# A change to a kernel

A Trainium2 kernel in raw Bass. Each change is traced through the code before it is run; then its result is given, and at the end why.

## The inputs

From the reference program:

~~~python
D_MODEL = 1024
BATCH = 1
SEQ = 512
DEPTH = 2
N_MIXERS = 4
D_FF = 2816
NORM_EPS = 1e-6
N_SUBLAYERS = 3
N_ADA = 3 * N_SUBLAYERS
POOL_WINDOWS = (2, 4, 8, 16)
POOL_GROUP = D_MODEL // len(POOL_WINDOWS)
POOL_MAX_W = max(POOL_WINDOWS)
FOX_HEADS = 16
FOX_HEAD_DIM = D_MODEL // FOX_HEADS
FOX_BLOCK = 128
S5_GROUP = 16
S5_GROUPS = D_MODEL // S5_GROUP
S5_STATE = 64
S5_DT_MIN = 1e-3
S5_DT_MAX = 1e-1
CONV_WIDTH = 3
LAYERS_PER_MIXER = tuple(len(range(m, DEPTH, N_MIXERS)) for m in range(N_MIXERS))
HEAD_DIM = 64
A_HEADS = 8
B_HEADS = 4
DILATED_CONFIGS = ((128, 1), (512, 4), (2048, 16))
MAX_WINDOW = 2048
Q_BLOCK = 128
A_WIDTH = A_HEADS * HEAD_DIM
B_QK_WIDTH = B_HEADS * 2 * HEAD_DIM
B_V_WIDTH = B_HEADS * 2 * HEAD_DIM
ATTN_IN = 3 * A_WIDTH + 2 * B_QK_WIDTH + B_V_WIDTH
ATTN_OUT = A_WIDTH + B_V_WIDTH
ATTN_SPLITS = (A_WIDTH, 2 * A_WIDTH, 3 * A_WIDTH, 3 * A_WIDTH + B_QK_WIDTH, 3 * A_WIDTH + 2 * B_QK_WIDTH)
LRU_WIDTH = D_MODEL
LRU_BLOCKS = 8
def setup_inputs(seed=0):
    out = dict(first_inputs(seed))
    for name, value in second_inputs(seed + 1).items():
        if name != "x":
            out[name + "_2"] = value
    return out
def setup_inputs(seed=0):
    import zlib
    import numpy as np
    out = dict(_drawn_inputs(seed))
    spreads = {}
    factors = {'norm_g': 3.893,
     'pool_scale': 3.228,
     'fox_q_gain': 8.0,
     'fox_k_gain': 8.0,
     'attn_norm_2': 3.626,
     'a_q_norm_2': 32.708,
     'a_k_norm_2': 40.372,
     'b_q_norm_2': 7.292,
     'b_k_norm_2': 7.352,
     'b_sub_norm_2': 157.857,
     'b_lam_q1_2': 32.448,
     'b_lam_k1_2': 200.0,
     'rec_norm_2': 20.439,
     'rec_conv_b_2': 13.783,
     'rec_gate_a_b_2': 58.646,
     'rec_gate_x_b_2': 57.278,
     'ffn_norm_2': 18.45,
     'ffn_conv_b_2': 31.924}
    for name, (base, spread) in spreads.items():
        noise = np.random.default_rng([zlib.crc32(name.encode()), seed]).standard_normal(out[name].shape)
        drawn = base * np.exp(spread * noise) if base else spread * noise
        out[name] = __import__('jax').numpy.asarray(drawn.astype(out[name].dtype))
    for name, factor in factors.items():
        out[name] = (out[name] * factor).astype(out[name].dtype)
    return out
~~~

## The kernel

This version passes the check below. Parts that the changes do not touch are left out, as marked.

~~~python
from contextlib import ExitStack, nullcontext
import numpy as np
import concourse.bass as bass
from concourse import mybir
F32, F32R, BF16, I32 = mybir.dt.float32, mybir.dt.float32r, mybir.dt.bfloat16, mybir.dt.int32
ALU = mybir.AluOpType
ACT = mybir.ActivationFunctionType
S, D, KT = 512, 1024, 8
DFF, FFN2 = 2816, 3072
NSUB = 6
ADA = 3 * D
EPS = 1e-6
RING = 4
HEADS, HD = 16, 64
MASKED = -1e30
RSQRT_SEED = float(0x5F3759DF)
SEG = [0, 128, 384, 768, 1280]
PAIRS = HEADS // 2
# ... lines 19 to 26 left out
COMBINED = 4
FINISHED = {True: (1, 2, 3, 4, 5, 6, 7, 8), False: (1, 2, 3, 5, 4, 6, 7, 8)}
SUM_SLOT = 3
# ... lines 30 to 63 left out
def make_plan(upto=None):
    seq = [("start", {})]
    for s in range(NSUB):
# ... lines 67 to 69 left out
        elif s == 4:
            seq += [("attproj", dict(fox=True)), ("attend", dict(fox=True)), ("project", dict(gate=s, src="attend"))]
        else:
            seq.append(("ffn", dict(gate=s, conv=None, halves=[(6, 12), (5, 10)])))
    seq += [("norm", dict(s=None, gain="attn_norm", gcol=0)), ("attproj", dict(fox=False)),
            ("attend", dict(fox=False)), ("project", dict(gate=None, src="attend")),
# ... lines 76 to 84 left out
    plan = []
    for i, (kind, f) in enumerate(seq):
        normed = i + 1 < len(seq) and seq[i + 1][0] == "norm"
        full = FULL_TILES[kind] if normed else 4
        st = dict(f, kind=kind, full=full, **at)
        plan.append(st)
        add = dict.fromkeys(at, 0)
        if kind == "norm":
            st["full"] = plan[-2]["full"]
# ... lines 94 to 113 left out
        elif kind == "attend":
# ... lines 115 to 123 left out
    for st, after in zip(plan, plan[1:] + [None]):
        st["next"] = after if after is not None and after["kind"] == "norm" else None
    return plan, at["c"]
def chunks_to(nt, t):
    return ((t + 1) * nt + 7) // 8
def build(nc, A, out, upto=None):
    plan, NCH = make_plan(upto)
    ctx = ExitStack()
    with ctx:
        def sb(name, shape, dt=F32, at=None):
            return (at or ctx).enter_context(nc.sbuf_tensor(name, shape, dt))
        def sem(name):
            return ctx.enter_context(nc.semaphore(name))
# ... lines 137 to 139 left out
        X = sb("X", [128, KT, S])
        HH = sb("HH", [128, KT, S], F32R)
        HL = sb("HL", [128, KT, S], F32R)
        with ExitStack() as hidden:
            AH = sb("AH", [128, 12, S], F32R, hidden)
            AL = sb("AL", [128, 12, S], F32R, hidden)
        arena = sb("arena", [128, 12 * 1024])
        with ExitStack() as squares:
            SH = sb("SH", [128, 4, S], F32R, squares)
            SL = sb("SL", [128, 4, S], F32R, squares)
        acc = sb("acc", [128, 2, ADA])
        piece = sb("piece", [128, 1536])
        with ExitStack() as temps:
            WK = sb("WK", [128, 4, S], F32, temps)
            SG = sb("SG", [128, 2, S], F32, temps)
            PR = sb("PR", [128, 2, S], F32, temps)
            HT = sb("HT", [128, 2, S], F32, temps)
# ... lines 157 to 161 left out
        ident = sb("ident", [128, 128])
# ... lines 163 to 165 left out
        ones = sb("ones", [128, 128])
        bones = sb("bones", [128, 128])
        bonesr = sb("bonesr", [128, 128], F32R)
        mod = sb("mod", [128, NSUB, 24])
        st4 = sb("st4", [128, 6, 4])
        sp4 = sb("sp4", [128, 8, KT])
        lam = sb("lam", [128, 8])
        gains = sb("gains", [128, 8])
        NM = sb("NM", [128, 4, 4])
# ... lines 175 to 180 stand in the diff
        KB = arena[:, 4096:8192].rearrange("p (k t) -> p k t", k=KT)
        VB = arena[:, 8192:12288].rearrange("p (k c) -> p k c", k=4)
        XIN = QB.rearrange("p k t -> p (k t)").rearrange("p (a c) -> p a c", a=4)
        ROOT0 = WK[:, 3, :]
        SH0 = HT[:, 1, :]
        ADA0 = arena[:, 4096:12288].rearrange("p (a c) -> p a c", a=8)
        condb = acc[:, 1, 0:1024]
        cond_row = PR[0:1, :, :].rearrange("p a c -> p (a c)")
        ada_tiles = [acc[:, 1, 1024:2048], acc[:, 1, 2048:3072], piece[:, 0:1024]]
        accf = acc[:, :, :].rearrange("p a c -> p (a c)")
        SP_ = accf[:, 0:5120].rearrange("p (s c) -> p s c", s=4)
        OT = accf[:, 5120:6144].rearrange("p (s q w) -> p s q w", s=2, q=4)
        OT_flat = lambda pair: OT[:, pair % 2, :, :].rearrange("p q w -> p (q w)")
# ... lines 194 to 214 left out
        def plain(fox, i):
            return fox or i >= COMBINED
        def tile_of(fox, i):
            return i if fox else SECOND[i]
        def before(pair, a, b):
            n = min(max(pair - PAIRS, 0), COMBINED)
            return a * (pair - n) + b * n
        def t_rounds(fox, i):
            return T_FIRST if fox else T_PLAIN if plain(fox, i) else T_COMBINED
# ... lines 224 to 229 stand in the diff
        bias_in = [sem(f"bias_in{i}") for i in range(4)]
        hi_done, lo_done, chunk_used, bank_free = (sem(n) for n in (
            "hi_done", "lo_done", "chunk_used", "bank_free"))
        ident_in, cond_in, mods_in, rest_in, bands_in = (sem(n) for n in (
            "ident_in", "cond_in", "mods_in", "rest_in", "bands_in"))
        x_in = [sem(f"x_in{i}") for i in range(2)]
        ones_done, identb_done, bonesr_done, first_squares, x_copied, root_kept = (sem(n) for n in (
            "ones_done", "identb_done", "bonesr_done", "first_squares", "x_copied", "root_kept"))
        x_copied_vec, x_copied_late = (sem(n) for n in ("x_copied_vec", "x_copied_late"))
        cond_wide, cond_done, ada0_step, ada_step = (sem(n) for n in (
            "cond_wide", "cond_done", "ada0_step", "ada_step"))
        xt_done, x_ready, sq_ready, sq_added, sq_used, mean_ready = (sem(n) for n in (
            "xt_done", "x_ready", "sq_ready", "sq_added", "sq_used", "mean_ready"))
        tile_done = sem("tile_done")
        seed_ready, root_ready, rb_ready = (sem(n) for n in (
            "seed_ready", "root_ready", "rb_ready"))
        ht_done, hh_done, h_ready, vec_step, act_step = (sem(n) for n in (
            "ht_done", "hh_done", "h_ready", "vec_step", "act_step"))
        gate_act, act_hi, a_ready, conv_base, tap_done, prod = (sem(n) for n in (
            "gate_act", "act_hi", "a_ready", "conv_base", "tap_done", "prod"))
        qk_square, qk_stat, qk_var, qk_root, qk_done, v_half = (sem(n) for n in (
            "qk_square", "qk_stat", "qk_var", "qk_root", "qk_done", "v_half"))
        qk_hi, qk_lo, f_read = (sem(n) for n in ("qk_hi", "qk_lo", "f_read"))
        f_neg, f_exp, f_log, cum_done, cum_out = (sem(n) for n in (
            "f_neg", "f_exp", "f_log", "cum_done", "cum_out"))
        score_done, s_ready, p_ready, tr_done, pt_act, pt_vec = (sem(n) for n in (
# ... lines 256 to 263 stand in the diff
        mixed, mixed_all, pooled = (sem(n) for n in ("mixed", "mixed_all", "pooled"))
        rc_base, rc_tap, rc_conv, rc_hi, rc_ready = (sem(n) for n in (
            "rc_base", "rc_tap", "rc_conv", "rc_hi", "rc_ready"))
        gate_used, gates_done, tanh_done, exp_done, t_read, root_done = (sem(n) for n in (
            "gate_used", "gates_done", "tanh_done", "exp_done", "t_read", "root_done"))
        ix_done, y_done, gelu_ready, y_prod, y_hi = (sem(n) for n in (
            "ix_done", "y_done", "gelu_ready", "y_prod", "y_hi"))
        out_rows, out_vec, out_act, out_done = (sem(n) for n in (
            "out_rows", "out_vec", "out_act", "out_done"))
# ... lines 273 to 291 left out
        def _(sp):
            x_rows = A["x"].rearrange("b (a p) c -> p (b a) c", p=128)
            nmod = COL["pscale"]
            sp.dma_start(ident[:, :], A["ident"]).then_inc(ident_in, 16)
            sp.dma_start(cond_row, A["params"][0:1, NCOL + NBAND:]).then_inc(cond_in, 16)
            for i in range(2):
                sp.dma_start(XIN[:, :, 512 * i:512 * i + 512], x_rows[:, :, 512 * i:512 * i + 512]).then_inc(x_in[i], 16)
            sp.dma_start(par[:, 0:nmod], A["params"][:, 0:nmod]).then_inc(mods_in, 16)
            def load(c, slot):
                sp.dma_start(raw[:, slot, :], A["stream"][c, :, :]).then_inc(raw_full[slot], 16)
            def load_ada0(k):
                for m in (2 * k, 2 * k + 1):
                    if m >= 8:
                        sp.wait_ge(ada0_step, m - 7)
                    j = k if m % 2 else 8 + k
                    sp.dma_start(ADA0[:, m % 8, :], A["stream"][NCH + j, :, :]).then_inc(ada0_in[m % 8], 16)
            load_ada0(0)
            load(0, 0)
            load(1, 1)
            load_ada0(1)
            load_ada0(2)
            load(2, 2)
            load_ada0(3)
            load(3, 3)
            for k in range(4, KT):
                load_ada0(k)
                sp.wait_ge(lo_done, k - 3)
                load(k, k - 4)
                if k == 4:
                    sp.dma_start(par[:, nmod:NCOL], A["params"][:, nmod:NCOL]).then_inc(rest_in, 16)
# ... lines 322 to 336 stand in the diff
            for a in range(4):
                sp.wait_ge(out_vec, a + 1)
                sp.dma_start(rows[:, a, 512:D], XOUT[:, a, 512:D]).then_inc(out_done, 16)
            sp.wait_ge(out_done, 80)
        @block.gpsimd
        def _(pl):
            steps = [0]
            def pool_link(ins):
                steps[0] += 1
# ... lines 346 to 349 left out
            for m, (s, j) in enumerate(ADA_ORDER):
                if m >= ADA_RING:
                    pl.wait_ge(ada_step, m + 1 - ADA_RING)
                pl.dma_start(ada_tiles[m % ADA_RING], A["stream"][NCH + s * NADA + j, :, :]).then_inc(ada_in[m % ADA_RING], 16)
            for st in plan:
                if st["kind"] == "attend":
                    if st["fox"]:
                        pl.wait_ge(rest_in, 48)
                        pl.wait_ge(cum_done, 1)
                        for qt in range(4):
                            pl.dma_start(negcum[:, SEG[qt]:SEG[qt + 1]], HT[0:HEADS, 0, 0:128 * (qt + 1)]).then_inc(cum_out, 16)
                        pl.wait_ge(cum_out, 64)
                    for i in range(PAIRS):
# ... lines 363 to 367 left out
                        for u in range(2):
                            h, slot = 2 * tile_of(st["fox"], i) + u, 2 * (pair % 2) + u
                            if st["fox"]:
                                pl.dma_start(TB[slot], negcum[h:h + 1, :].broadcast_to((128, SEG[4]))).then_inc(bias_in[slot], 16)
                            else:
                                table = h if h < 8 else 8 + (h - 8) // 2
                                pl.dma_start(TB[slot], A["alibi"][table, :, :]).then_inc(bias_in[slot], 16)
                        for u in range(2) if st["fox"] else ():
                            slot = 2 * (pair % 2) + u
                            pl.wait_ge(bias_in[slot], 16 * (i // 2 + 1))
                            for qt in range(4):
                                diagonal = TB[slot][:, SEG[qt + 1] - 128:SEG[qt + 1]]
                                ins = pl.tensor_tensor(diagonal, diagonal, maskf[:, :], ALU.add)
                            ins.then_inc(bias_masked, 1)
                        if not st["fox"] and i >= COMBINED:
                            k = i - COMBINED
                            v, y, t = pst[:, 0, :], RS[:, k % 2, :], pst[:, 1, :]
                            pl.wait_ge(sub_summed, 4 * k + 4)
# ... lines 386 to 410 left out
        def _(act):
            at = dict(split=0)
            F = nc.scalar.activation
            def split(c, dc=0):
# ... lines 415 to 418 left out
                F(wh[:, r, :], raw[:, r, :], ACT.Copy).then_inc(hi_done, 1)
            def split_until(n):
                while at["split"] < min(n, NCH):
# ... lines 422 to 427 left out
            F(identb[:, :], ident[:, :], ACT.Copy).then_inc(identb_done, 1)
# ... lines 429 to 432 left out
            def late_constants():
                act.wait_ge(rest_in, 48)
                F(bonesr[:, :], bones[:, :], ACT.Copy).then_inc(bonesr_done, 1)
# ... lines 436 to 439 left out
            def x_copy(k):
                act.wait_ge(xt_done, k + 1)
                F(X[:, k, :], PS[k // 4][:, k % 4, :], ACT.Copy).then_inc(x_copied if k < 4 else x_copied_late, 1)
# ... lines 443 to 445 left out
            def square(nm, k, h=None):
# ... lines 447 to 453 left out
                slot = (i - 1) % 3 if i >= 1 and k else SUM_SLOT
                F(WK[:, slot, cols(h)], X[:, k, cols(h)], ACT.Square).then_inc(sq_ready, 1)
# ... lines 456 to 459 left out
            def h_hi(nm, j):
# ... lines 461 to 468 left out
                else:
                    F(HH[:, k, cols(h)], src, ACT.Copy).then_inc(hh_done, 1)
# ... lines 471 to 499 left out
            def pair_exp(pair, i, rounds):
                n = 0
                for rnd, qts in enumerate(ROUNDS):
                    for u in range(2):
                        for qt in qts:
# ... lines 505 to 507 left out
                            slot = 2 * (pair % 2) + u
                            act.wait_ge(s_ready, 8 * pair + n)
                            if n == 1 and pair >= 2:
                                act.wait_ge(rz_ready, pair - 1)
                            seg = SP_[:, slot, SEG[qt]:SEG[qt + 1]]
                            F(seg, seg, ACT.Exp, bias=NM[:, slot, qt:qt + 1], scale=-1.0,
                              accum_out=Z[:, slot, qt:qt + 1]).then_inc(p_ready, 1)
            def hidden_group(st, e, g, c_end, cv, j, dt, it):
# ... lines 516 to 534 left out
                F(dst, PR[:, :, :], ACT.Copy).then_inc(act_hi, 1)
            for st in plan:
                kind, c, g = st["kind"], st["c"], st["g"]
                if kind == "norm":
                    m = st["m"]
                    if m == 0:
# ... lines 541 to 544 left out
                        F(ROOT0.rearrange("p (h t) -> p h t", h=2), root_bank(PS[0], None), ACT.Copy).then_inc(root_kept, 1)
# ... lines 546 to 567 left out
                elif kind == "ffn":
                    e, cv, j = st["e"], st["cv"], 0
                    c_last = c + sum(4 * ng + nt for ng, nt in st["halves"])
                    for ng, nt in st["halves"]:
                        pairs = ng // 2
                        if st is plan[2] and c == st["c"]:
# ... lines 574 to 582 left out
                        with act.Fori(0, pairs) if pairs else nullcontext(0) as it:
# ... lines 584 to 595 left out
                        if st is plan[2] and c < c_last - nt:
# ... lines 597 to 604 left out
                elif kind == "poolmix":
                    for part in range(2):
                        act.wait_ge(chunk_used, c + part + 1)
                        F(ZT[:, 0:2, 512 * part:512 * part + 512], PS[(g + part) % 2][:, 0:2, :], ACT.Copy).then_inc(mixed, 1)
# ... lines 609 to 615 left out
                elif kind == "attproj":
                    def square_hi(idx, t):
                        act.wait_ge(qk_square, idx + 1)
                        F(SH[:, t, :], WK[:, t, :], ACT.Copy).then_inc(qk_hi, 1)
                    for i in range(4):
# ... lines 621 to 633 left out
                        for t in range(4):
                            F(dst[:, t, :], PS[g % 2][:, t, :], ACT.Copy).then_inc(act_step, 1)
# ... lines 636 to 650 left out
                        c, g = c_end, g + 1
                    split_until(c + 4 + RING)
                    pair_exp(st["a"] // 2, 0, (0, 1))
                    split_until(c + 7 + RING)
                    pair_exp(st["a"] // 2, 0, (2,))
                    act.wait_ge(chunk_used, c + 8)
                    F(VB[:, 2:4, 512:1024], PS[(g + 1) % 2][:, 2:4, :], ACT.Copy).then_inc(v_half, 1)
                elif kind == "attend":
                    p0, fox = st["a"] // 2, st["fox"]
# ... lines 660 to 672 stand in the diff
                        if 1 <= i <= PAIRS:
                            b = p0 + i - 1
                            if b >= 1:
                                act.wait_ge(pv_done, b)
                            m = 0
                            for r, (bank, mine) in enumerate(t_rounds(fox, i - 1)):
                                n = min(4, 10 * (1 + plain(fox, i - 1)) - m)
                                if mine:
                                    act.wait_ge(tr_done, before(b, 5, 3) + r + 1)
                                    F(PTS[:, m:m + n, :], attend_bank(bank, g)[:, 0:128 * n], ACT.Copy).then_inc(pt_act, 1)
                                m += n
                        if 1 <= i < PAIRS:
                            pair_exp(p0 + i, i, (2,))
                        if 2 <= i <= PAIRS + 1:
                            b = p0 + i - 2
                            act.wait_ge(pv_read, b + 1)
                            if plain(fox, i - 2):
                                F(HH[:, tile_of(fox, i - 2), :], OT_flat(b), ACT.Copy).then_inc(o_hi, 1)
                            else:
                                if i >= 3:
                                    act.wait_ge(sub_summed, 4 * (i - 2))
                                if i >= 4:
                                    act.wait_ge(sub_root, i - 3)
                                for qt in range(4):
                                    F(SQ_JUNK[:, qt, :], OT[:, b % 2, qt, :], ACT.Square, accum_out=SZ[:, b % 2, qt:qt + 1])\
                                        .then_inc(sub_summed, 1)
                elif kind == "rec":
# ... lines 700 to 704 left out
                    def rec_hi(t):
                        act.wait_ge(rc_conv, t + 1)
                        F(AH[:, t, :], WK[:, t % 4, :], ACT.Copy).then_inc(rc_hi, 1)
# ... lines 708 to 726 left out
                    def bank_read(done, n, order):
                        act.wait_ge(done, n)
# ... lines 729 to 741 left out
                    def y_high(t):
                        act.wait_ge(y_prod, t + 1)
                        F(HH[:, t, :], gelu_at(t // 4)[:, t % 4, :], ACT.Copy).then_inc(y_hi, 1)
# ... lines 745 to 790 left out
                elif kind == "finish":
                    act.wait_ge(xt_done, KT + 2)
                    for a in range(4):
                        F(XOUT[:, a, 512:D], PS[g % 2][:, a, :], ACT.Copy).then_inc(out_act, 1)
# ... lines 795 to 805 left out
        def _(dve):
# ... lines 807 to 812 left out
            def split(c, dc=0):
                r = c % RING
                dve.wait_ge(hi_done, dc + (c + 1))
                TT(wl[:, r, :], raw[:, r, :], wh[:, r, :].bitcast(F32), ALU.subtract).then_inc(lo_done, 1)
# ... lines 817 to 820 left out
            def rsqrt(y, v, t, last=None):
                link(TS(y.bitcast(I32), v.bitcast(I32), -0.5, RSQRT_SEED, ALU.mult, ALU.add))
                for i in range(3):
# ... lines 824 to 826 left out
                    if i == 2 and last is not None:
                        ins.then_inc(last, 1)
# ... lines 829 to 1033 left out
            def pair_scores(pair, i, fox, g, rounds):
                if 0 in rounds and i >= 2:
                    dve.wait_ge(tr_done, before(pair - 1, 5, 3))
                for rnd, qts in enumerate(ROUNDS):
                    for u in range(2) if rnd in rounds else ():
                        slot = 2 * (pair % 2) + u
                        if rnd == 0 and fox:
                            dve.wait_ge(bias_masked, 2 * pair + u + 1)
                        elif rnd == 0:
                            dve.wait_ge(bias_in[slot], 16 * (4 + i // 2 + 1))
                        dve.wait_ge(score_done, 6 * pair + 2 * rnd + u + 1)
                        for qt in qts:
                            w, o = 128 * (qt + 1), (128 if qt == 2 else 0)
                            nc.vector.tensor_tensor_reduce(
                                SP_[:, slot, SEG[qt]:SEG[qt + 1]], attend_bank(u + 2 * (rnd == 1), g)[:, o:o + w],
                                TB[slot][:, SEG[qt]:SEG[qt + 1]], -1.0, 3e38,
                                ALU.add, ALU.min, NM[:, slot, qt:qt + 1]).then_inc(s_ready, 1)
            def pair_sums(pair, i, fox):
                slot = 2 * (pair % 2)
                dve.wait_ge(p_ready, 8 * pair + 8)
                if plain(fox, i):
                    nc.vector.reciprocal(rz[:, slot:slot + 2, :], Z[:, slot:slot + 2, :]).then_inc(rz_ready, 1)
                    return
                link(nc.vector.reciprocal(rz[:, slot:slot + 2, :], Z[:, slot:slot + 2, :]))
                link(TS(rz[:, slot + 1, :], rz[:, slot + 1, :], lam[:, 5:6], None, ALU.mult))
                TT(rz[:, slot + 1, :], rz[:, slot + 1, :], Z[:, slot, :], ALU.mult).then_inc(rz_ready, 1)
                dve.wait_ge(rz_ready, pair + 1)
                for qt in (3, 2, 1, 0):
                    first, second = (SP_[:, slot + u, SEG[qt]:SEG[qt + 1]] for u in range(2))
                    STT(first, second, rz[:, slot + 1, qt:qt + 1], first, ALU.mult, ALU.add).then_inc(combined, 1)
# ... lines 1064 to 1087 left out
            for st in plan:
# ... lines 1089 to 1147 left out
                elif kind == "ffn":
# ... lines 1149 to 1152 left out
                    for ng, nt in st["halves"]:
                        if ada:
                            paired = st is plan[2] and c == st["c"]
# ... lines 1156 to 1162 left out
                            for u in range(2 if paired else 0, ng):
                                for i in range(4):
                                    split_until(c + RING + 1 + i)
                                    n = (2 if i < 3 else 1) if st is plan[2] else 1 if i < 3 else 2
# ... lines 1167 to 1173 left out
                        with dve.Fori(0, pairs) if pairs else nullcontext(0) as it:
# ... lines 1175 to 1218 left out
                elif kind == "attproj":
                    for i in range(4):
                        c += 4
                        if st["fox"] and i == 0:
# ... lines 1223 to 1235 left out
                            nc.vector.tensor_tensor_scan(HT[0:HEADS, 0, :], ones[0:HEADS, 0:1].broadcast_to((HEADS, S)), p,
# ... lines 1237 to 1260 left out
                    split_until(c + 4 + RING)
                    pair_scores(st["a"] // 2, 0, st["fox"], g + 2, (0, 1))
                    split_until(c + 7 + RING)
                    pair_scores(st["a"] // 2, 0, st["fox"], g + 2, (2,))
                    dve.wait_ge(chunk_used, c + 8)
                    nc.vector.tensor_copy(VB[:, 0:2, 512:1024], PS[(g + 1) % 2][:, 0:2, :]).then_inc(v_half, 1)
                    dve.wait_ge(v_half, 2 if st["fox"] else 4)
                    dve.sem_inc(bank_free, 1)
# ... lines 1269 to 1288 stand in the diff
                                    dve.wait_ge(o_turned, i - 3)
                                TT(OT[:, b % 2, :, :], attend_bank(6, g).rearrange("p (q w) -> p q w", q=4),
                                   rz[:, 2 * (b % 2), :].unsqueeze(2).broadcast_to((128, 4, 128)), ALU.mult)\
                                    .then_inc(pv_read, 1)
                        if 1 <= i < PAIRS:
                            pair_scores(p0 + i, i, fox, g, (2,))
                        if 3 <= i and not plain(fox, i - 3):
                            b = p0 + i - 3
                            ot = OT[:, b % 2, :, :]
                            dve.wait_ge(sub_root, i - 3 + 1)
                            TT(ot, ot, RS[:, b % 2, :].unsqueeze(2).broadcast_to((128, 4, 128)), ALU.mult)\
                                .then_inc(sub_normed, 1)
                        if 4 <= i < 4 + COMBINED and not fox:
                            k = SECOND[i - 4]
                            dve.wait_ge(o_hi, p0 + FINISHED[fox][i - 4])
                            STT(HL[:, k, :], attend_bank(TURN_BANK, g), gains[:, 6:7], HH[:, k, :].bitcast(F32),
                                ALU.mult, ALU.subtract).then_inc(o_ready, 1)
                        if 1 <= i <= PAIRS:
                            b = p0 + i - 1
# ... lines 1308 to 1310 left out
                            for r, (bank, on_act) in enumerate(t_rounds(fox, i - 1)):
                                n = min(4, 10 * (1 + plain(fox, i - 1)) - m)
                                if not on_act:
                                    dve.wait_ge(tr_done, before(b, 5, 3) + r + 1)
                                    nc.vector.tensor_copy(PTS[:, m:m + n, :], attend_bank(bank, g)[:, 0:128 * n])\
                                        .then_inc(pt_vec, 1)
                                m += n
                        if 2 <= i <= PAIRS + 1 and plain(fox, i - 2):
                            k = tile_of(fox, i - 2)
                            dve.wait_ge(o_hi, p0 + FINISHED[fox][i - 2])
                            TT(HL[:, k, :], OT_flat(p0 + i - 2), HH[:, k, :].bitcast(F32), ALU.subtract)\
                                .then_inc(o_ready if i - 2 < KT - 1 else bank_free, 1)
                elif kind == "rec":
                    c0 = c
                    def y_lo(t):
                        dve.wait_ge(y_hi, t + 1)
                        TT(HL[:, t, :], gelu_at(t // 4)[:, t % 4, :], HH[:, t, :].bitcast(F32), ALU.subtract)\
                            .then_inc(o_ready, 1)
                    def rec_tap(t, tap):
# ... lines 1330 to 1334 left out
                        y = WK[:, t % 4, sh:S]
                        STT(y, PS[(g0 + t // 4) % 2][:, t % 4, 0:S - sh], par[:, col:col + 1], y, ALU.mult, ALU.add)\
# ... lines 1337 to 1414 left out
        def _(pe):
            MM = nc.tensor.matmul
            def unit(c, half, g, operands, first, last, dc=0, swap=False, lo_after=None, signal=None, after_halves=False):
                r = c % RING
                if half == 0:
                    pe.wait_ge(lo_done, dc + (c + 1))
# ... lines 1421 to 1429 left out
                else:
                    for j in range(4):
# ... lines 1432 to 1437 left out
                        for i, (l, x) in enumerate(trio):
                            mm = MM(PS[g % 2][:, j, :], l, x, start=(first and i == 0), stop=(last and i == 2),
                                    skip_group_check=after_halves)
# ... lines 1441 to 1462 left out
            def halved_units(c, g, nm, inserts, skip_after):
                ps, m = PS[g % 2], nm["m"]
                for h in range(2):
                    for k in range(m):
                        cc, at_ = c + k // 2 + (k > skip_after), nm["h"] + h * m + k + 1
                        if k % 2 == 0:
                            pe.wait_ge(lo_done, cc + 1)
                        hh, hl = HH[:, k, cols(h)], HL[:, k, cols(h)]
                        first = h == 0 and k == 0
# ... lines 1472 to 1497 left out
            def keep_busy(g, n):
                for _ in range(n):
                    MM(PS[g % 2][:, 1, :], identb[:, :], identb[:, :].unsqueeze(1).broadcast_to((128, 4, 128)),
                       start=True, stop=True, skip_group_check=True)
            def square_sums(nm, h):
                ps = PS[nm["g"] % 2]
                pe.wait_ge(sq_added, nm["sa"] + x_parts(nm).index((7, h)))
                for a in (2 * h, 2 * h + 1):
                    mm = MM(ps[:, 2 + h, STAT + a:STAT + a + 1], WK[:, SUM_SLOT, 128 * a:128 * a + 128], ones[:, 0:1],
                            start=True, stop=True, skip_group_check=True)
                mm.then_inc(sq_used, 1)
            def first_pair(c, g, nm):
                def part(u, r, k, w, x, start, stop):
                    for j in range(4):
                        o = 512 * (k % 2) + 128 * j
                        mm = MM(PS[(g + u) % 2][:, j, :], w[:, r, o:o + 128], x[:, k, :], start=start, stop=stop)
                    return mm
                def high(u, k):
# ... lines 1516 to 1518 left out
                    pe.wait_ge(lo_done, cc + 1)
# ... lines 1520 to 1537 left out
            def spread_root(nm, h):
                ps, halves = PS[nm["g"] % 2], (h,) if nm["n"] else (0, 1)
                pe.wait_ge(root_ready, norm_at(nm, h))
                for a in (a for half in halves for a in (2 * half, 2 * half + 1)):
                    o = 128 * (a % 2)
                    mm = MM(ps[:, 2 + a // 2, o:o + 128], st4[:, 1, a:a + 1].broadcast_to((128, 128)), ident[:, :],
                            start=True, stop=True, skip_group_check=True)
                mm.then_inc(rb_ready, 1)
            def turn_back(g, half):
# ... lines 1547 to 1550 left out
                for a in range(4):
                    for k in range(4):
                        mm = nc.tensor.transpose(PS[g % 2][:, a, 128 * k:128 * k + 128],
                                                 X[:, 4 * half + k, 128 * a:128 * a + 128], ident[:, :])
                mm.then_inc(xt_done, 1)
            def last_rows(st, c, g, nt):
                pe.wait_ge(bank_free, g - 1)
                for k in range(nt):
                    r, w = (c + k // 2) % RING, slice(512 * (k % 2), 512 * (k % 2) + 512)
                    if k % 2 == 0:
                        pe.wait_ge(lo_done, c + k // 2 + 1)
                    for a in range(4):
                        t = slice(128 * a, 128 * a + 128)
                        for i, (l, x) in enumerate(((AH[:, k, t], wh[:, r, w]), (AH[:, k, t], wl[:, r, w]),
                                                    (AL[:, k, t], wh[:, r, w]))):
                            mm = MM(PS[g % 2][:, a, :], l, x, start=(k == 0 and i == 0), stop=(k == nt - 1 and i == 2))
# ... lines 1567 to 1574 left out
            def tilewise(st, c, g, nt, operand, ready=None):
# ... lines 1576 to 1578 left out
                for t, h in order:
                    if h == 1:
                        pe.wait_ge(x_ready, x_count(nm, x_parts(nm).index((4 + t, 0))))
                    for k in range(nt):
                        b = t * nt + k
                        r = (c + b // 8) % RING
                        if b % 8 == 0 or k == 0:
                            pe.wait_ge(lo_done, c + b // 8 + 1)
# ... lines 1587 to 1596 left out
                        for i, (l, x) in enumerate(((wh[:, r, w], xh), (wh[:, r, w], xl), (wl[:, r, w], xh))):
                            mm = MM(PS[g % 2][:, t, cols(h)], l, x, start=(k == 0 and i == 0),
                                    stop=(k == nt - 1 and i == 2), skip_group_check=True)
# ... lines 1600 to 1603 left out
            def score_mms(pair, k, g, rounds):
                for rnd, qts in enumerate(ROUNDS):
                    for qt in qts if rnd in rounds else ():
                        w, o = 128 * (qt + 1), (128 if qt == 2 else 0)
                        for u in range(2):
                            rows = slice(64 * u, 64 * u + 64)
                            mm = MM(attend_bank(u + 2 * (rnd == 1), g)[:, o:o + w], QB[rows, k, 128 * qt:128 * qt + 128],
                                    KB[rows, k, 0:w], start=True, stop=True, skip_group_check=True)
                            if qt == qts[-1]:
                                mm.then_inc(score_done, 1)
# ... lines 1614 to 1629 stand in the diff
                        for u in range(2):
                            at_, n = 10 * u + KT_AT[kt], 4 - kt
                            mm = MM(bank[64 * u:64 * u + 64, 128 * kt:512], VB[:, kt, col + 64 * u:col + 64 * u + 64],
                               PTS[:, at_:at_ + n, :].rearrange("p n q -> p (n q)"), start=(kt == 0), stop=(kt == 3),
                               skip_group_check=True)
                else:
                    for qt in range(4):
                        for kt in range(qt + 1):
# ... lines 1638 to 1643 stand in the diff
                    blocks = [(u, kt, qt) for u in range(2) for kt, qt in BLOCKS]
                else:
                    pe.wait_ge(combined, 4 * (i + 1))
                    blocks = [(0, kt, qt) for kt, qt in BLOCKS]
# ... lines 1648 to 1653 stand in the diff
                        pe.wait_ge(pt_act, before(pair, 2, 2) + 1)
                    if r == 4 and not fox:
                        pe.wait_ge(pt_vec, before(pair, 3, 1) + 1)
                    for m, (u, kt, qt) in enumerate(blocks[4 * r:4 * r + 4]):
                        mm = nc.tensor.transpose(attend_bank(bank, g)[:, 128 * m:128 * m + 128],
                                                 SP_[:, 2 * (pair % 2) + u, SEG[qt] + 128 * kt:SEG[qt] + 128 * kt + 128],
                                                 ident[:, :])
                    mm.then_inc(tr_done, 1)
            def turn_pair(pair, i, fox, g):
                pe.wait_ge(sub_normed, i + 1)
                if i:
                    pe.wait_ge(o_ready, KT - 1 + FINISHED[fox][i - 1])
                for qt in range(4):
                    mm = nc.tensor.transpose(attend_bank(TURN_BANK, g)[:, 128 * qt:128 * qt + 128],
                                             OT[:, pair % 2, qt, :], ident[:, :])
                mm.then_inc(o_turned, 1)
# ... lines 1670 to 1673 left out
            for st in plan:
                kind, c, g, n = st["kind"], st["c"], st["g"], st["n"]
                h_ready_at = lambda k: [(h_ready, st["h"] - KT + k + 1)]
                nm = plan[plan.index(st) - 1] if kind in ("ffn", "attproj", "rec", "poolmix") else None
                if kind == "start":
                    pe.wait_ge(ones_done, 1)
                    pe.wait_ge(cond_in, 16)
                    for i in range(2):
                        mm = MM(PS[1][:, 2 + i, :], ones[0:1, :], PR[0:1, i, :], start=True, stop=True,
                                skip_group_check=True)
# ... lines 1684 to 1687 left out
                    for k in range(KT):
# ... lines 1689 to 1692 left out
                        for a in range(4):
                            mm = nc.tensor.transpose(PS[k // 4][:, k % 4, 128 * a:128 * a + 128],
                                                     XIN[:, a, 128 * k:128 * k + 128], ident[:, :])
# ... lines 1696 to 1702 left out
                elif kind == "ffn":
                    e = st["e"]
                    c_last = c + sum(4 * ng + nt for ng, nt in st["halves"])
                    for ng, nt in st["halves"]:
                        pairs, e2 = ng // 2, e
                        if nm:
                            if st is plan[2]:
# ... lines 1710 to 1714 left out
                        with pe.Fori(0, pairs) as it:
# ... lines 1716 to 1721 left out
                        for half in range(2):
                            if half == 1 and c + nt // 2 == c_last and st is plan[-2]:
# ... lines 1724 to 1730 left out
                elif kind == "poolmix":
                    for h in range(2):
                        for part in range(2):
                            pe.wait_ge(lo_done, c + part + 1)
# ... lines 1735 to 1739 left out
                            for kk in range(4):
                                k, w = 4 * part + kk, slice(256 * kk, 256 * kk + 256)
                                pe.wait_ge(h_ready, nm["h"] + KT * h + k + 1)
                                for a in (2 * h, 2 * h + 1):
                                    o, t = ps[:, a, 256 * (kk // 2):256 * (kk // 2) + 256], slice(128 * a, 128 * a + 128)
                                    for i, (l, x) in enumerate(((HH[:, k, t], wh[:, r, w]), (HH[:, k, t], wl[:, r, w]),
                                                                (HL[:, k, t], wh[:, r, w]))):
                                        mm = MM(o, l, x, start=(kk == 0 and i == 0), stop=(kk == 3 and i == 2),
                                                skip_group_check=True)
# ... lines 1749 to 1756 left out
                    def pool(d, h=None):
                        half, j, o = d // 4, d % 4, d // 2 * 2 * BAND
                        for b in {None: (0, 1, 2, 3), 0: (0, 1), 1: (1, 2, 3)}[h]:
# ... lines 1760 to 1762 left out
                            mm = MM(PS[(g + 2 + half) % 2][:, j, 128 * b + lo:128 * b + hi], ZT[:, b, 128 * d:128 * d + 128],
                                    bands[:, w + lo:w + hi], start=(b == (1 if h else 0)),
                                    stop=(b == (1 if h == 0 else 3)), skip_group_check=True)
# ... lines 1766 to 1779 left out
                elif kind == "attproj":
                    q = st["q"]
                    def stat(gq, ts, idx):
                        def go():
                            pe.wait_ge(bonesr_done, 1)
                            for t in ts:
                                pe.wait_ge(qk_lo, idx + t + 1)
                                MM(PS[gq % 2][:, t, :], bonesr[:, :], SH[:, t, :], start=True, stop=False)
                                MM(PS[gq % 2][:, t, :], bonesr[:, :], SL[:, t, :], start=False, stop=True).then_inc(qk_stat, 1)
                        return go
                    def forget(c=c, g=g):
                        pe.wait_ge(bank_free, g)
                        pe.wait_ge(h_ready, st["h"])
                        pe.wait_ge(lo_done, c + 4)
                        r = (c + 3) % RING
                        for k in range(KT):
                            w = slice(128 * k, 128 * k + 128)
                            for i, (l, x) in enumerate(((wh[:, r, w], HH[:, k, :]), (wh[:, r, w], HL[:, k, :]),
                                                        (wl[:, r, w], HH[:, k, :]))):
                                mm = MM(PS[(g + 1) % 2][:, 0, :], l, x, start=(k == 0 and i == 0), stop=(k == KT - 1 and i == 2))
# ... lines 1800 to 1822 left out
                            inserts = None
                        c, g = c + 4 + with_forget, g + 1
                elif kind == "attend":
                    p0, fox = st["a"] // 2, st["fox"]
                    for i in range(PAIRS + 2):
                        if 1 <= i < PAIRS:
                            pe.wait_ge(s_ready, 8 * (p0 + i))
                            score_mms(p0 + i, tile_of(fox, i), g, (0, 1))
                        if i >= 2:
# ... lines 1832 to 1837 stand in the diff
                        if 1 <= i <= PAIRS:
                            transposes(p0 + i - 1, i - 1, fox, g)
                        if i >= 3 and not plain(fox, i - 3):
                            turn_pair(p0 + i - 3, i - 3, fox, g)
                elif kind == "project":
                    if st["src"] == "attend":
                        ga = g - 1
                        attended = plan[plan.index(st) - 1]
                        pe.wait_ge(pv_read, attended["a"] // 2 + PAIRS)
                        order = range(KT) if attended["fox"] else SECOND
                        def ready(k):
                            if k == KT - 1:
                                return [(bank_free, ga + 1)]
                            return [(o_ready, st["o"] - (KT - 1) + max(k + 1, KT - 2))]
                    else:
                        order = range(KT)
                        def ready(k):
                            return [(o_ready, st["o"] - KT + k + 1)]
# ... lines 1856 to 1966 left out
    at, to = np.arange(128)[:, None], np.arange(BAND)[None]
# ... lines 1968 to 1974 left out
def _tables():
    ident = np.eye(128, dtype=np.float32)
# ... lines 1977 to 1986 left out
        for qt in range(4):
            alibi[h, :, SEG[qt]:SEG[qt + 1]] = b[128 * qt:128 * qt + 128, 0:128 * (qt + 1)]
    return ident, mask, bones, alibi
def kernel(**inputs):
# ... lines 1991 to 1993 left out
    ident, mask, bones, alibi = _tables()
# ... lines 1995 to 2003 left out
~~~

## The check

Each version is built for the chip and then run in the instruction-level simulator with its race detector on. The run must end, and the outputs must be finite and agree with the reference within bounds. A version can fail by a data race, a semaphore race, a deadlock, NaN or inf, wrong values, a read of memory that it has not written, or a refusal by the build. The simulator fills memory that was never written with NaN and refuses most reads of bytes that still belong to an earlier tile.

## Change 1, to the kernel above

~~~diff
--- before.py
+++ after.py
@@ -175,6 +175,7 @@
         Z = sb("Z", [128, 4, 4])
         rz = sb("rz", [128, 4, 4])
         SZ = sb("SZ", [128, 2, 4])
+        rz_rows = sb("rz_rows", [8, 2, 128])
         RS = sb("RS", [128, 2, 4])
         pst = sb("pst", [128, 2, 4])
         QB = arena[:, 0:4096].rearrange("p (k t) -> p k t", k=KT)
@@ -224,6 +225,7 @@
         def attend_bank(b, g):
             return PS[(g + b // 4) % 2][:, b % 4, :]
         negcum = nc.dram_tensor("negcum", (HEADS, SEG[4]), F32, kind="Internal").ap()
+        recips = [nc.dram_tensor(f"recips{n}", (2, 4, 128), F32, kind="Internal").ap() for n in range(2 * PAIRS - COMBINED)]
         raw_full = [sem(f"raw_full{r}") for r in range(RING)]
         ada0_in = [sem(f"ada0_in{i}") for i in range(8)]
         ada_in = [sem(f"ada_in{i}") for i in range(ADA_RING)]
@@ -256,8 +258,9 @@
             "score_done", "s_ready", "p_ready", "tr_done", "pt_act", "pt_vec"))
         pv_done, pv_read, sub_normed, o_turned, o_hi, o_ready = (sem(n) for n in (
             "pv_done", "pv_read", "sub_normed", "o_turned", "o_hi", "o_ready"))
-        bias_masked, rz_ready, combined, sub_summed, rz_spread, rz_copied = (sem(n) for n in (
-            "bias_masked", "rz_ready", "combined", "sub_summed", "rz_spread", "rz_copied"))
+        bias_masked, rz_ready, combined, sub_summed, rz_turned, rz_row = (sem(n) for n in (
+            "bias_masked", "rz_ready", "combined", "sub_summed", "rz_turned", "rz_row"))
+        rz_out, rz_in = (sem(n) for n in ("rz_out", "rz_in"))
         pool_step, sub_root = (sem(n) for n in ("pool_step", "sub_root"))
         lam_dot, lam_exp, sp_neg, sp_exp = (sem(n) for n in (
             "lam_dot", "lam_exp", "sp_neg", "sp_exp"))
@@ -322,15 +325,43 @@
                     sp.dma_start(maskf[:, :], A["mask"]).then_inc(rest_in, 16)
                     sp.dma_start(bones[:, :], A["bones"]).then_inc(rest_in, 16)
             sp.dma_start(bands[:, 0:NBAND], A["params"][:, NCOL:NCOL + NBAND]).then_inc(bands_in, 16)
-            rounds = NCH // RING
-            if rounds > 2:
-                with sp.Fori(2, rounds) as i:
-                    for r in range(RING):
-                        sp.wait_ge(lo_done, i * RING + (r + 1 - RING))
-                        load(i * RING + r, r)
-            for c in range(max(rounds, 2) * RING, NCH):
-                sp.wait_ge(lo_done, c + 1 - RING)
-                load(c, c % RING)
+            def load_chunks(a, b):
+                first, last = min(-(-a // RING), b // RING), b // RING
+                for c in range(a, min(first * RING, b)):
+                    sp.wait_ge(lo_done, c + 1 - RING)
+                    load(c, c % RING)
+                if first < last:
+                    with sp.Fori(first, last) as i:
+                        for r in range(RING):
+                            sp.wait_ge(lo_done, i * RING + (r + 1 - RING))
+                            load(i * RING + r, r)
+                for c in range(max(last * RING, a), b):
+                    sp.wait_ge(lo_done, c + 1 - RING)
+                    load(c, c % RING)
+            def spread_sums(pair, i, fox, st):
+                n = before(pair, 1, 0)
+                row = recips[n]
+                sp.wait_ge(rz_row, n + 1)
+                sp.dma_start(row.rearrange("u q p -> (u q) p"), rz_rows[:, n % 2, :])\
+                    .then_inc(rz_out, 16)
+                sp.wait_ge(rz_out, 16 * (n + 1))
+                if not fox:
+                    sp.wait_ge(o_turned, min(i - 1, COMBINED))
+                if i >= 2 and plain(fox, i - 2):
+                    sp.wait_ge(o_ready, st["o"] + FINISHED[fox][i - 2])
+                for u in range(2):
+                    sp.dma_start(OT_flat(pair)[64 * u:64 * u + 64, :],
+                                 row[u:u + 1, :, :].rearrange("u q p -> u (q p)").broadcast_to((64, S)))\
+                        .then_inc(rz_in, 16)
+            done = 2 * RING
+            for st in plan:
+                if st["kind"] == "attend":
+                    load_chunks(done, st["c"] + RING + 3)
+                    done = st["c"] + RING + 3
+                    for i in range(PAIRS):
+                        if plain(st["fox"], i):
+                            spread_sums(st["a"] // 2 + i, i, st["fox"], st)
+            load_chunks(done, NCH)
             rows = out[0].rearrange("(a p) c -> p a c", p=128)
             sp.wait_ge(out_rows, 1)
             sp.dma_start(rows[:, :, 0:512], XOUT[:, :, 0:512]).then_inc(out_done, 16)
@@ -660,13 +691,15 @@
                     for i in range(PAIRS + 2):
                         if 1 <= i < PAIRS:
                             pair_exp(p0 + i, i, (0,))
-                        if 2 <= i <= PAIRS + 1 and plain(fox, i - 2):
-                            act.wait_ge(rz_spread, before(p0 + i - 1, 1, 0))
-                            if not fox:
-                                act.wait_ge(o_turned, min(i - 3, COMBINED))
-                            F(OT_flat(p0 + i - 2), attend_bank(7, g), ACT.Copy).then_inc(rz_copied, 1)
                         if 1 <= i < PAIRS:
                             pair_exp(p0 + i, i, (1,))
+                        if 1 <= i <= PAIRS and plain(fox, i - 1):
+                            n = before(p0 + i - 1, 1, 0)
+                            act.wait_ge(rz_turned, n + 1)
+                            if n >= 2:
+                                act.wait_ge(rz_out, 16 * (n - 1))
+                            F(rz_rows[:, n % 2, :], attend_bank(7, g)[0:8, 0:128], ACT.Copy)\
+                                .then_inc(rz_row, 1)
                         if 4 <= i < 4 + COMBINED and not fox:
                             act.wait_ge(o_turned, i - 4 + 1)
                             F(HH[:, SECOND[i - 4], :], attend_bank(TURN_BANK, g), ACT.Copy, scale=gains[:, 6:7]).then_inc(o_hi, 1)
@@ -1269,20 +1302,20 @@
                 elif kind == "attend":
                     p0, fox = st["a"] // 2, st["fox"]
                     for i in range(PAIRS + 2):
+                        if 1 <= i <= PAIRS and plain(fox, i - 1):
+                            pair_sums(p0 + i - 1, i - 1, fox)
                         if 1 <= i < PAIRS:
                             pair_scores(p0 + i, i, fox, g, (0,))
                         if 1 <= i <= PAIRS and not plain(fox, i - 1):
                             pair_sums(p0 + i - 1, i - 1, fox)
                         if 1 <= i < PAIRS:
                             pair_scores(p0 + i, i, fox, g, (1,))
-                        if 1 <= i <= PAIRS and plain(fox, i - 1):
-                            pair_sums(p0 + i - 1, i - 1, fox)
                         if 2 <= i <= PAIRS + 1:
                             b = p0 + i - 2
                             dve.wait_ge(pv_done, b + 1)
                             if plain(fox, i - 2):
                                 o = OT_flat(b)
-                                dve.wait_ge(rz_copied, before(b + 1, 1, 0))
+                                dve.wait_ge(rz_in, 32 * before(b + 1, 1, 0))
                                 TT(o, attend_bank(6, g), o, ALU.mult).then_inc(pv_read, 1)
                             else:
                                 if i >= 4:
@@ -1614,16 +1647,6 @@
             def value_mms(pair, i, fox, g):
                 bank, slot, col = attend_bank(6, g), 2 * (pair % 2), 128 * tile_of(fox, i)
                 pe.wait_ge(pt_act, before(pair + 1, 2, 2))
-                if plain(fox, i):
-                    pe.wait_ge(rz_ready, pair + 1)
-                    if not fox:
-                        pe.wait_ge(pt_vec, before(pair, 3, 1) + 2)
-                    for qt in range(4):
-                        for u in range(2):
-                            mm = MM(attend_bank(7, g)[64 * u:64 * u + 64, 128 * qt:128 * qt + 128],
-                                    rz[:, slot + u, qt:qt + 1].broadcast_to((128, 64)), ident[:, :],
-                                    start=True, stop=True, skip_group_check=True)
-                    mm.then_inc(rz_spread, 1)
                 pe.wait_ge(pt_vec, before(pair + 1, 3, 1))
                 if plain(fox, i):
                     for kt in range(4):
@@ -1638,6 +1661,11 @@
                             mm = MM(bank[:, 128 * qt:128 * qt + 128], PTS[:, KT_AT[kt] + qt - kt, :], VB[:, kt, col:col + 128],
                                     start=(kt == 0), stop=(kt == qt), skip_group_check=True)
                 mm.then_inc(pv_done, 1)
+            def turn_recips(pair, g):
+                slot = 2 * (pair % 2)
+                pe.wait_ge(rz_ready, pair + 1)
+                MM(attend_bank(7, g)[0:8, 0:128], rz[:, slot:slot + 2, :].rearrange("p u q -> p (u q)"), ident[:, :],
+                   start=True, stop=True, skip_group_check=True).then_inc(rz_turned, 1)
             def transposes(pair, i, fox, g):
                 if plain(fox, i):
                     pe.wait_ge(p_ready, 8 * pair + 8)
@@ -1648,6 +1676,8 @@
                 for r, (bank, _) in enumerate(t_rounds(fox, i)):
                     if bank == 6 and r < 3 and pair >= 1:
                         pe.wait_ge(pv_read, pair)
+                    if r == 3 and fox:
+                        pe.wait_ge(rz_row, before(pair, 1, 0) + 1)
                     if r == 4 and fox:
                         pe.wait_ge(pt_act, before(pair, 2, 2) + 1)
                     if r == 3 and not fox:
@@ -1832,6 +1862,9 @@
                             value_mms(p0 + i - 2, i - 2, fox, g)
                         if 1 <= i < PAIRS:
                             pe.wait_ge(s_ready, 8 * (p0 + i) + 4)
+                        if 1 <= i <= PAIRS and plain(fox, i - 1):
+                            turn_recips(p0 + i - 1, g)
+                        if 1 <= i < PAIRS:
                             score_mms(p0 + i, tile_of(fox, i), g, (2,))
                         if i == 1:
                             pe.wait_ge(bank_free, g)
~~~

### Trace

1. Hunks in order.
 - New SBUF tile `rz_rows` [8, 2, 128], 1 KiB per partition.
 - Twelve DRAM tensors `recips`.
 - `rz_spread`/`rz_copied` become `rz_turned`/`rz_row`, plus `rz_out` and `rz_in`.
 - The SP stream is rebuilt: `load_chunks`, `spread_sums`, and a walk over the attend stages.
 - ACT drops the bank 7 to `OT` copy and gains a bank 7 to `rz_rows` copy.
 - DVE moves `pair_sums` of plain pairs earlier and waits on `rz_in`.
 - PE drops the spread matmuls and the waits `rz_ready` and `pt_vec ... + 2`; it gains `turn_recips` and an `rz_row` wait at `r == 3 and fox`.

2. Operands. `turn_recips` has stationary `rz[:, slot:slot+2, :]`, [128, 8], and moving `ident` [128, 128]. Both are F32, and the output is [8, 128] in bank 7, 512 bytes on partitions 0–7. ACT reads PSUM and writes SBUF partitions 0–7. Row u*4+q matches `"u q p -> (u q) p"`. The broadcast DMA gives each 64 rows 512 values, q-major, matching `OT_flat`. The growth is small and the total cannot be formed. Layout closes.

3. Does SP starve the chunk stream while it serves pairs? For attend, `load_chunks(done, c+7)` ends with chunk c+6, which waits `lo_done >= c+3`. In attproj, `split_until(c + 7 + RING)` is c'+11, and `chunk_used, c + 8` ends that stage, so attend's c is c'+8 and c'+11 equals c+3. The target is met before attend begins. Inside `load_chunks`, with a=8, first=2 and last=b//4, then any tail chunks; the next call starts at b and issues the chunks up to the next multiple of 4 before its loop. Every chunk is issued once. This closes.

4. Can the moved `pair_sums` hang? DVE at i=1 waits `p_ready >= 8*p0+8`. ACT finished `pair_exp(..., (2,))` for that pair in attproj. At i=3 the exps of index 2 ended on ACT in trip 2, fed by DVE's round 2 of trip 2. PE's `turn_recips` needs `rz_ready`, now issued before the scores. ACT's copy comes after exp rounds 0 and 1 of index i, whose scores PE issued at the top of trip i. At i=8 only the copy remains. No cycle appears.

5. Does `turn_recips` at fox i=1 overwrite V in bank 7 before `pe.wait_ge(bank_free, g)`, which comes later? It waits `rz_ready >= p0+1`. DVE issues that reciprocal after `dve.wait_ge(v_half, 2 ...)`, so ACT's read of V banks 2:4 has ended. At i=2 and later, `value_mms(i-2)` first waits `pt_act` and `pt_vec` for all copies of that pair. The incoming edge closes.

6. `rz_rows` reuse. Copy n=2 waits `rz_out >= 16`, copy n=3 waits 32. SP issues the row-out DMA n only after waiting for row n-1's 16, so the count has one meaning. The DRAM write is followed by `sp.wait_ge(rz_out, 16 * (n + 1))` before it is read back. This closes.

7. `OT` reuse by DMA. Fox i=2 waits `o_ready >= o + FINISHED[0]` = o+1, the DVE read of index 0, which itself follows `o_hi`. Second attention i=4 waits `o_turned >= 3`, the turn of index 2, same parity; i=5 waits 4; i=6 waits `o_ready >= o+4`. The slots are protected.

8. Is `rz_in` unambiguous? Each plain pair adds 32 through two DMAs, and DVE waits `rz_in >= 32 * before(b + 1, 1, 0)`: 32 for fox pair 0, 64 for pair 1. SP never waits on `rz_in`. Trace of pairs 0 and 1:
 - SP issues both DMAs of pair 0 and proceeds at once to pair 1.
 - Pair 1 needs `rz_row >= 2`, `rz_out >= 32`, and no `o_ready` (`i >= 2` is false).
 - `rz_row` 2 comes from ACT in trip 2, after `turn_recips(1)`, after DVE's `pair_sums(1)`.
 - That reciprocal is the first thing DVE does in trip 2. The wait for `rz_in >= 32` comes later in the same trip, after two score rounds.

 So nothing orders pair 1's two DMAs after DVE's wait for pair 0. With them in flight, 32 can be formed from part of pair 0 and part of pair 1. The Trainium skill's DMA page states this case: completion is not FIFO per issuing engine, and two in-flight DMAs on one semaphore can let a wait pass early. It asks for one semaphore per in-flight slot. `rz_out` does not help.

9. Does a later guard repair it? For pair 2, `o_ready >= o+1` follows DVE's use of pair 0, so pairs two apart are ordered. Neighbours are not: pair 3's DMAs wait for index 1's `HL`, not for pair 2's `rz_in`. The ambiguity therefore recurs for every neighbouring pair, the last being indices 6 and 7. By contrast, `bias_in` and `raw_full` keep one semaphore per slot.

10. Who protects bank 7 on the outgoing side? In fox, `r == 3` waits `rz_row`. The table `T_FIRST` is left out, but in fox the removed spread waited, apart from `rz_ready`, only for `pt_act`, consistent with bank 7 first used there. In the second attention no `rz_row` wait exists. There, `r == 3` waits `pt_act ... + 1` and `r == 4` waits `pt_vec ... + 1`, the shape of three banks with two reuses, and the removed wait `pt_vec ... + 2` implied a DVE reader of bank 7. If bank 7 comes at r below 3, a transpose can overwrite the reciprocals while ACT still owes its copy, since ACT does exp rounds first. A wait on `pv_read, pair` concerns the previous pair only. `T_PLAIN` is not printed, so this is a strong suspicion of a second fault, met in a later stage.

11. `rz` reuse: the reciprocal of pair+2 needs `p_ready` of scores that PE issues after `turn_recips(pair)`, so it is ordered.

12. Weighing. The shared `rz_in` is fully visible in printed lines and is met in the first attention, at pairs 0 and 1. The bank 7 overwrite comes later and rests on an unseen table. The forecast is a failure by a wait on `rz_in` that the increments of two pairs can meet; a data race on `OT` or bank 7 is the runner-up.

Verdict before the run: it fails with a semaphore race (chance of passing: 17 in 100).

### Result

The version failed with a semaphore race.

~~~text
SemaphoreRace: SP (I-150) increments semaphore 196:rz_in from 32 to 48 and is not ordered after DVE (I-6230)'s wait for it >= 32, which can be met by SP (I-145) (incremented it to 16), SP (I-146) (incremented it to 32) and also by SP (I-146) (incremented it to 32) and this update: on hardware the wait may pass after either.
~~~

## Trying a fix

Step 8 found it: `I-145` and `I-146` fill pair 0's 32, and `I-150` is pair 1's first broadcast. By step 9, pairs two apart are ordered, so two semaphores chosen by `n % 2` suffice. Step 10's likely bank 7 overwrite gets its `rz_row` wait too.

~~~diff
--- before.py
+++ after.py
@@ -261,5 +261,6 @@
         bias_masked, rz_ready, combined, sub_summed, rz_turned, rz_row = (sem(n) for n in (
             "bias_masked", "rz_ready", "combined", "sub_summed", "rz_turned", "rz_row"))
-        rz_out, rz_in = (sem(n) for n in ("rz_out", "rz_in"))
+        rz_out = sem("rz_out")
+        rz_in = [sem(f"rz_in{i}") for i in range(2)]
         pool_step, sub_root = (sem(n) for n in ("pool_step", "sub_root"))
         lam_dot, lam_exp, sp_neg, sp_exp = (sem(n) for n in (
@@ -353,5 +354,5 @@
                     sp.dma_start(OT_flat(pair)[64 * u:64 * u + 64, :],
                                  row[u:u + 1, :, :].rearrange("u q p -> u (q p)").broadcast_to((64, S)))\
-                        .then_inc(rz_in, 16)
+                        .then_inc(rz_in[n % 2], 16)
             done = 2 * RING
             for st in plan:
@@ -1316,5 +1317,5 @@
                             if plain(fox, i - 2):
                                 o = OT_flat(b)
-                                dve.wait_ge(rz_in, 32 * before(b + 1, 1, 0))
+                                dve.wait_ge(rz_in[before(b, 1, 0) % 2], 32 * (before(b, 1, 0) // 2 + 1))
                                 TT(o, attend_bank(6, g), o, ALU.mult).then_inc(pv_read, 1)
                             else:
@@ -1677,5 +1678,5 @@
                     if bank == 6 and r < 3 and pair >= 1:
                         pe.wait_ge(pv_read, pair)
-                    if r == 3 and fox:
+                    if bank == 7 and plain(fox, i):
                         pe.wait_ge(rz_row, before(pair, 1, 0) + 1)
                     if r == 4 and fox:
~~~

Each semaphore now receives 32 per use, and SP's `o_ready` or `o_turned` wait puts the next use after DVE's previous wait. The `bank == 7` wait follows the table itself and covers both attentions; ACT's copy needs only scores issued earlier, so no cycle appears. One more semaphore is needed. The residual risk is a fault in the second attention, whose tables are left out. A pass is the likelier outcome. Chance of passing: 80 in 100.

The patched version passed the check.

The pass bears out the two `rz_in` semaphores in the simulator; the patched version was not run on a chip. They cure the race and add no wait. The bank 7 hunk was not tested alone and rests on the left-out `T_FIRST` and `T_PLAIN`; the cure of the `rz_in` race does not need it. "ACT's copy needs only scores issued earlier" is false: it also waits `rz_turned` and, from n = 2, `rz_out`.

## Why change 1 failed

The rule is in the Trainium skill's DMA page: completion is not FIFO per issuing engine, so two in-flight DMAs that share a semaphore can let a wait pass early. Before the change ACT's copies filled `OT`, each raising `rz_copied` by 1 in one engine's order. On a chip the values could be wrong: DVE could multiply `OT` bytes that have not landed (not run).

The trace in hindsight. The forecast was right. Step 8 decided it: it set DVE's waits against pair 1's unguarded DMAs.

Step 9 goes too far in saying that the ambiguity recurs for every neighbouring pair. In the second attention the DMAs of index 5 wait for `o_turned` 4. That turn follows `sub_normed` 4, which DVE raises in trip 6 after its `rz_in` wait for index 4, so those two neighbours are ordered. The forecast does not rest on them.

Step 10's second fault, bank 7 overwritten in the second attention, rested on the left-out `T_PLAIN`. The failing run ended on the semaphore race, so no run shows that fault. The patched version guards against it with a wait for `rz_row` wherever `bank == 7 and plain(fox, i)`, but its pass does not prove the old guard unsafe. Step 3 took attend's `c` as c'+8, partly from left-out lines; the passing run supports its closing in the simulator. `load_chunks` issues each chunk from `a` up to `b` once whatever the remainder of `b`.

To carry over. When a change moves an operand onto DMAs that all count on one semaphore, check whether the next increment is ordered after the consumer's wait, or after the increments which that wait counts. If it is ordered after neither, give each in-flight slot its own semaphore and order reuse of that slot, or let the issuing queue wait for the earlier full count, as SP does on `rz_out`.
